# A change to a kernel

A Trainium2 kernel in raw Bass. Each change is traced through the code before it is run; then its result is given, and at the end why.

## The inputs

From the reference program:

~~~python
D_MODEL = 1024
BATCH = 1
SEQ = 1024
DEPTH = 2
DEC_BATCH = 8
DEC_SEQ = 1
PAST_LEN = 8192
PAGE_SIZE = 128
N_EVEN = (DEPTH + 1) // 2
N_ODD = DEPTH // 2
S5_WIDTH = D_MODEL // 2
S5_GROUP = 16
S5_GROUPS = S5_WIDTH // S5_GROUP
S5_STATE = 64
MLA_HEADS = 16
MLA_NOPE = 64
MLA_ROPE = 32
MLA_V = 64
MLA_Q_LORA = 384
MLA_KV_LORA = 256
MLA_THETA = 10000.0
MLA_SCALE = 1.0 / math.sqrt(MLA_NOPE + MLA_ROPE)
SWA_HEADS = 16
SWA_KV_HEADS = 4
SWA_HD = 64
SWA_GQ = SWA_HEADS // SWA_KV_HEADS
WINDOW = 128
ROT_DIM = SWA_HD // 4
ROPE_THETA = 500000.0
SWA_SCALE = 1.0 / math.sqrt(SWA_HD)
D_FF = 2816
CONV_W = 3
EPS = 1e-6
NEG = -1e30
Q_BLOCK = 128
EVEN_IN = S5_WIDTH + MLA_Q_LORA + MLA_KV_LORA + MLA_ROPE
EVEN_MIX = S5_WIDTH + MLA_HEADS * MLA_V
ODD_IN = (SWA_HEADS + 2 * SWA_KV_HEADS) * SWA_HD
ODD_MIX = SWA_HEADS * SWA_HD
kernel_name = 'hybrid_s5_mla_swa_convffn_step'
~~~

The reference program's inputs, by name, type and shape:

~~~text
x_prompt: float32 [1, 1024, 1024]
x_sample: float32 [8, 1, 1024]
page_table: int32 [8, 64]
state_s5_re: float32 [1, 8, 32, 64]
state_s5_im: float32 [1, 8, 32, 64]
cache_mla_ckv: float32 [1, 640, 128, 256]
cache_mla_krope: float32 [1, 640, 128, 32]
cache_swa_k: float32 [1, 8, 128, 4, 64]
cache_swa_v: float32 [1, 8, 128, 4, 64]
state_ffn_conv: float32 [2, 8, 2, 2816]
norm_mix: float32 [2, 1024]
norm_ffn: float32 [2, 1024]
final_norm: float32 [1024]
e_w_in: float32 [1, 1024, 1184]
e_s5_lam_re: float32 [1, 32, 64]
e_s5_lam_im: float32 [1, 32, 64]
e_s5_log_dt: float32 [1, 32]
e_s5_b_re: float32 [1, 32, 64, 16]
e_s5_b_im: float32 [1, 32, 64, 16]
e_s5_c_re: float32 [1, 32, 16, 64]
e_s5_c_im: float32 [1, 32, 16, 64]
e_s5_d: float32 [1, 512]
e_s5_w_glu: float32 [1, 512, 512]
e_s5_b_glu: float32 [1, 512]
e_q_norm: float32 [1, 384]
e_w_uq: float32 [1, 384, 16, 96]
e_kv_norm: float32 [1, 256]
e_w_uk: float32 [1, 256, 16, 64]
e_w_uv: float32 [1, 256, 16, 64]
e_w_out: float32 [1, 1536, 1024]
o_w_in: float32 [1, 1024, 1536]
o_sinks: float32 [1, 16]
o_w_out: float32 [1, 1024, 1024]
f_w_gate: float32 [2, 1024, 2816]
f_w_up: float32 [2, 1024, 2816]
f_conv_w: float32 [2, 3, 2816]
f_conv_b: float32 [2, 2816]
f_w_down: float32 [2, 2816, 1024]
~~~

## The kernel

This version passes the check below. Parts that the changes do not touch are left out, as marked.

~~~python
import math
from contextlib import ExitStack
import numpy as np
import concourse.bass as bass
from concourse import mybir
F32 = mybir.dt.float32
F32R = mybir.dt.float32r
I32 = mybir.dt.int32
ALU = mybir.AluOpType
ACT = mybir.ActivationFunctionType
AX = mybir.AxisListType.X
P = 128
D = 1024
KD = D // P
T = 1024
NS = 8
NT = T + NS
TT = NT // 3
# ... lines 19 to 28 left out
H = 16
NOPE, ROPE, DV = 64, 32, 64
KVH, HD = 4, 64
# ... lines 32 to 36 left out
SWA_SCALE = 1.0 / float(np.sqrt(HD))
MAGIC = 12582912.0
class Chain:
    def __init__(self, eng, sem, start):
        self.eng, self.sem, self.n, self.local = eng, sem, start, 0
    def mark(self, ins):
        self.n = self.n + 1
        self.local += 1
        ins.then_inc(self.sem, 1)
    def settle(self):
        self.eng.wait_ge(self.sem, self.n)
    def link(self, ins):
        self.mark(ins)
        self.settle()
    def enter(self, i, per):
        self.base, self.local = self.n, 0
        self.n = self.base + i * per
    def leave(self, count, per):
        assert self.local == per, (self.local, per)
        self.n = self.base + count * per
class Slabs:
    def __init__(self, nc, sb, sem, ones):
        self.nc, self.ones = nc, ones
        self.raw = sb("slab_raw", [P, 2, KD, P])
# ... lines 61 to 64 left out
        self.split_done = [sem(f"slab_split_done{s}") for s in range(2)]
# ... lines 66 to 68 left out
        self.rows = 0
    def take(self, pairs):
        n = self.used
        self.used += pairs
        return n
    def load(self, sp, s, n, kc, src):
        sp.wait_ge(self.split_done[s], n + 1)
        sp.dma_start(self.raw[:, s, 0:kc, :], src).then_inc(self.raw_in[s], 16)
# ... lines 77 to 84 left out
    def split(self, pool, s, n, kc):
        nc, raw = self.nc, self.raw[:, s, 0:kc, :]
        hi = self.hi[:, s, 0:kc, :]
        pool.wait_ge(self.raw_in[s], (n + self.rows) * 16 + 16)
        pool.wait_ge(self.mm_done[s], n + 1)
        one = self.ones[:, 0:1].unsqueeze(2).broadcast_to((P, kc, P))
        nc.gpsimd.tensor_tensor(hi, raw, one, ALU.mult).then_inc(self.hi_done[s], 1)
        pool.wait_ge(self.hi_done[s], n + 1)
        nc.gpsimd.tensor_tensor(self.lo[:, s, 0:kc, :], raw, hi.bitcast(F32),
                                ALU.subtract).then_inc(self.split_done[s], 1)
    def products(self, pe, s, n, kc, x_hi, x_lo, before=()):
# ... lines 96 to 108 left out
def build(nc, A, O):
    with ExitStack() as outer:
        def scope(ctx):
            def sb(name, shape, dt=F32):
                return ctx.enter_context(nc.sbuf_tensor("sb_" + name, shape, dt))
            def ps(name, shape, dt=F32):
                return ctx.enter_context(nc.psum_tensor("ps_" + name, shape, dt))
            return sb, ps
        def sem(name):
            return outer.enter_context(nc.semaphore(name))
        osb, _ = scope(outer)
        const_in = sem("const_in")
        ones = osb("ones", [P, P])
        slabs = Slabs(nc, osb, sem, ones)
        ident = osb("ident", [P, P])
# ... lines 124 to 134 left out
        dve_chain, act_chain = sem("dve_chain"), sem("act_chain")
        chain_at = {"dve": 0, "act": 0}
        V = nc.vector
# ... lines 138 to 142 left out
            def _(sp):
                sp.dma_start(ident[:, :], A["ident"]).then_inc(const_in, 16)
                sp.dma_start(swap16[:, :], A["swap16"]).then_inc(const_in, 16)
                sp.dma_start(gains[:, :], A["gains"]).then_inc(const_in, 16)
                sp.dma_start(gq[:, :], A["gq"]).then_inc(const_in, 16)
                sp.wait_ge(const_in, CONST_LOADS * 16)
            @block.vector
            def _(dve):
                nc.vector.memset(ones[:, :], 1.0)
                nc.vector.memset(eps[:, :], EPS)
                for s in range(2):
                    dve.sem_inc(slabs.split_done[s], 1)
                    dve.sem_inc(slabs.mm_done[s], 1)
                    dve.sem_inc(slabs.free[s], 1)
# ... lines 157 to 207 left out
        par, vec, halfpi = small("s5_par", [P, 3, NTILE5]), small("s5_vec", [P, 12, NTILE5]), small("s5_halfpi", [P, 1])
# ... lines 209 to 218 left out
        with ExitStack() as ctx:
# ... lines 220 to 237 left out
            with nc.Block() as block:
# ... lines 239 to 258 left out
                def _(pool):
                    with pool.Fori(0, 5) as i:
                        for s in range(2):
                            slabs.split(pool, s, i + n0, KD)
# ... lines 263 to 314 left out
                def _(dve):
# ... lines 316 to 344 left out
                    def double(j, n0, n1):
# ... lines 346 to 348 left out
                        c0, s0 = tab[:, 0, :, n0:n1], tab[:, 1, :, n0:n1]
# ... lines 350 to 431 left out
        zsb, _ = scope(mid)
# ... lines 433 to 452 left out
        mask = rotary.enter_context(nc.sbuf_tensor("sb_mla_mask", [P, 2, P], F32))
# ... lines 454 to 459 left out
        with ExitStack() as ctx:
# ... lines 461 to 484 left out
            with nc.Block() as block:
                @block.sync
                def _(sp):
                    sp.dma_start(bg[:, :], A["s5_bglu"]).then_inc(glu_in, 16)
                    sp.wait_ge(ca_done, 1)
                    sp.dma_start(wg, A["s5_wglu"].rearrange("m p k c -> p m k c")).then_inc(glu_in, 16)
                    sp.wait_ge(hs_done, 1)
                    store(sp, O["s5_s"].rearrange("r p s n -> p r s n"), hs[:, :, :, :])
                    sp.wait_ge(fin_done, 1)
                    store(sp, O["s5_p"].rearrange("r p s -> p r s"), sp_out[:, :, :])
                    sp.wait_ge(out_sem, stores[0])
                @block.tensor
                def _(pe):
                    MM = nc.tensor.matmul
# ... lines 499 to 611 left out
                def _(dve):
# ... lines 613 to 659 left out
                    c0, c1 = over(czw[:, 0], 4), over(czw[:, 1], 4)
# ... lines 661 to 746 left out
                def _(sp):
                    sp.dma_start(rot[:, :, :], A["rot_mla"]).then_inc(rot_in, 16)
                    fetch_heads(sp, 0)
                    sp.dma_start(mask[:, :, :], A["masks"]).then_inc(mask_in, 16)
                @block.tensor
                def _(pe):
                    pe.wait_ge(glu_in, 32)
                    for m in range(4):
                        if m >= 2:
                            pe.wait_ge(gate_done, 7 + m - 1)
                        for t in range(3):
                            for k in range(4):
                                last_mm = nc.tensor.matmul(out[:, m % 2, t, 0:TT], wg[:, m, k, :],
                                                           mix5[:, k, t * TT:(t + 1) * TT], start=k == 0, stop=k == 3)
                        last_mm.then_inc(mm_done, 1)
                @block.scalar
                def _(act):
                    for c in range(5):
                        cols = slice(0, LAT_COLS[c])
                        nc.scalar.copy(lat_hi[c][:, cols], z[:, 4 + c, cols]).then_inc(gate_done, 1)
                    act.wait_ge(mla_in, 32)
                    nc.scalar.copy(wq_hi[:, :, :], wq[:, :, :]).then_inc(gate_done, 1)
                    nc.scalar.copy(wkv_hi[:, :, :], wkv[:, :, :]).then_inc(gate_done, 1)
                    act.wait_ge(glu_in, 32)
                    for m in range(4):
                        act.wait_ge(mm_done, m + 1)
                        nc.scalar.activation(gate[:, m, :].rearrange("p (a b) -> p a b", a=3), out[:, m % 2, :, 0:TT],
                                             ACT.Sigmoid, bias=bg[:, m:m + 1]).then_inc(gate_done, 1)
                @block.vector
                def _(dve):
                    for c in range(5):
                        cols = slice(0, LAT_COLS[c])
                        dve.wait_ge(gate_done, c + 1)
                        V.tensor_tensor(lat_lo[:, c, cols], z[:, 4 + c, cols], lat_hi[c][:, cols].bitcast(F32), ALU.subtract)
                    for q, (lo_w, w, hi_w) in enumerate(((wq_lo, wq, wq_hi), (wkv_lo, wkv, wkv_hi))):
                        dve.wait_ge(gate_done, 6 + q)
                        V.tensor_tensor(lo_w[:, :, :], w[:, :, :], hi_w[:, :, :].bitcast(F32), ALU.subtract)
        HG, QK = 4, NOPE + ROPE
        with ExitStack() as ctx:
# ... lines 786 to 818 left out
            with nc.Block() as block:
                @block.sync
                def _(sp):
                    with sp.Fori(0, 3) as gi:
                        sp.wait_ge(proj, gi * NPROJ + NPROJ)
                        fetch_heads(sp, gi + 1)
                    sp.wait_ge(proj, 4 * NPROJ)
                    sp.wait_ge(dve_ev, 4 * 5)
                    sp.dma_start(wukT[:, :, :], A["w_ukT"]).then_inc(dec_w_in, 16)
                    sp.dma_start(wuv[:, :, :], A["w_uv"]).then_inc(dec_w_in, 16)
                    sp.dma_start(sel[:, :], A["sel"]).then_inc(dec_w_in, 16)
# ... lines 830 to 857 left out
                def _(pe):
                    MM = nc.tensor.matmul
                    with pe.Fori(0, 4) as gi:
# ... lines 861 to 866 left out
                        def queries(tile, b0):
                            rows = slice(tile * P, (tile + 1) * P)
# ... lines 869 to 873 left out
                        def keys(tile, b0):
                            rows = slice(tile * P, (tile + 1) * P)
# ... lines 876 to 1056 left out
        with ExitStack() as ctx:
# ... lines 1058 to 1068 left out
            m_all, l_all = sb("dec_m", [P, NS]), sb("dec_l", [P, NS])
# ... lines 1070 to 1097 left out
            with nc.Block() as block:
                @block.sync
                def _(sp):
                    sp.dma_start(page_row[:, :], A["pages"].rearrange("(o n) p -> o (n p)", o=1)).then_inc(pages_in, 16)
                    sp.wait_ge(pages_in, 16)
                    for w in range(WU):
                        fetch_sp(sp, w)
                @block.tensor
                def _(pe):
                    MM = nc.tensor.matmul
# ... lines 1108 to 1121 left out
                    def own_values():
                        for n in range(NS):
                            for half in range(2):
                                m = MM(bank[0:H, 4 + n // 2, (n % 2) * KVL + half * P:(n % 2) * KVL + (half + 1) * P],
                                       cn[:, half, n, :], ident[:, :], start=True, stop=True)
                        m.then_inc(own_done, 1)
# ... lines 1128 to 1207 left out
                def _(dve):
# ... lines 1209 to 1292 left out
                    nh = lambda ap: ap.rearrange("p (n h) -> p n h", h=H)
# ... lines 1294 to 1302 left out
        GROUPS = (4, 6, 6, 6)
        FIRST = [sum(GROUPS[:q]) for q in range(len(GROUPS))]
        FFN_PAIRS = 4 * len(GROUPS)
# ... lines 1306 to 1363 left out
        def x_act(act, layer, m, gain, n_ffn, highs=()):
# ... lines 1365 to 1419 left out
        def w_sum(dve, at_pair, q):
# ... lines 1421 to 1424 left out
            elif q == 1:
                dve.wait_ge(slabs.raw_in[0], n(16, 16 * W_BEFORE[at_pair.layer] + 16))
                dve.wait_ge(ffn_sum, n(4, 1))
                V.tensor_tensor(wt2[:, :, :], wt[:, :, :], w_gate[0], ALU.subtract).then_inc(ffn_sum, 1)
            elif q == 2:
                dve.wait_ge(ffn_lo, n(7, 2))
                dve.wait_ge(ffn_sum, n(4, 2))
                V.tensor_tensor(wt[:, :, :], wt2[:, :, :], w_gate[1], ALU.subtract).then_inc(ffn_sum, 1)
            else:
                V.tensor_tensor(w_up[0], w_gate[0], w_up[0], ALU.subtract).then_inc(ffn_sum, 1)
# ... lines 1435 to 1447 left out
        def ffn_sp(sp, layer, n):
# ... lines 1449 to 1451 left out
            rows = lambda f, s: A["f_w_gu"][layer, one(f), s].rearrange("a p k m -> p (a k) m")
# ... lines 1453 to 1455 left out
            for s in range(2):
                sp.wait_ge(slabs.split_done[s], n + 1)
                sp.dma_start(slabs.raw[:, s, :, :], rows(0, s)).then_inc(slabs.raw_in[s], 16)
            def next_rows(p):
                for s in range(2):
                    sp.wait_ge(ffn_lo, p.n(7, 6 + s))
                    sp.dma_start(slabs.raw[:, s, :, :], rows(p.f(1), s)).then_inc(slabs.raw_in[s], 16)
# ... lines 1463 to 1488 left out
        def ffn_pool(pool, layer, n):
            slabs.rows += KF
            with pool.Fori(0, KF) as ci:
                p = Pair(layer, 0, ci)
                for q in range(7):
                    pool.wait_ge(ffn_hi, p.n(7, q + 1))
                    nc.gpsimd.tensor_tensor(w_slot(slabs.lo, q), W_FROM[q], w_slot(slabs.hi, q).bitcast(F32),
                                            ALU.subtract).then_inc(ffn_lo, 1)
# ... lines 1497 to 1512 left out
        def ffn_sums(pe, i):
            pe.wait_ge(norm_added, 7 * i + 7)
            for t in range(3):
                nc.tensor.matmul(ffn_sum_at(t), ones[:, :], acc[:, t * TT:(t + 1) * TT], start=True, stop=True).then_inc(norm_sum, 1)
# ... lines 1517 to 1592 left out
        def a_low(dve, layer, grp, k):
            dve.wait_ge(ffn_ahi, layer * KF + FIRST[grp] + k + 1)
            a_h, a_l = (t[:, k, :] for t in g_parts[grp])
            V.tensor_tensor(a_l, g_f32[grp][:, k, :], a_h.bitcast(F32), ALU.subtract).then_inc(ffn_alo, 1)
        def ffn_act(act, layer, n, i):
            bA, bB, bC, bD = ffn_banks()
            def pair(p, kind, held=()):
# ... lines 1600 to 1656 left out
        def ffn_dve(dve, ch, layer, n, i, x, last, count=KD):
            bA, bB, bC, bD = ffn_banks()
            CH = 5
            def pair(p, kind, held=()):
# ... lines 1661 to 1665 left out
                def up_sums():
# ... lines 1667 to 1670 left out
                    V.tensor_tensor(two(vb), two(s1), bC, ALU.subtract).then_inc(ffn_left, 1)
# ... lines 1672 to 1704 left out
                if kind == "first":
# ... lines 1706 to 1712 left out
                    V.tensor_tensor(two(g_half[1]), two(vb), bD, ALU.subtract).then_inc(ffn_left, 1)
# ... lines 1714 to 1788 left out
        m_parts = lambda p, passes: ((mB_hi, mB_lo), (mA_hi, mA_lo))[(passes - 1 - p) % 2]
        z1 = at("z1", 16, [P, 12, NT])
# ... lines 1791 to 1806 stand in the diff
        def out_pe(pe, passes, n, p0):
            for p in range(passes):
                x_hi, x_lo = m_parts(p, passes)
# ... lines 1810 to 1816 left out
        def out_parts(act, src, p, passes, n):
# ... lines 1818 to 1820 left out
            for k in range(4):
                nc.scalar.copy(m_parts(p, passes)[0][:, k, :], src(k)).then_inc(part_hi, 1)
        def out_rests(dve, src, p, passes, p0):
            for k in range(4):
                dve.wait_ge(part_hi, p0 + 4 * p + k + 1)
                m_hi, m_lo = m_parts(p, passes)
                V.tensor_tensor(m_lo[:, k, :], src(k), m_hi[:, k, :].bitcast(F32),
                                ALU.subtract).then_inc(part_lo, 1)
# ... lines 1829 to 1866 left out
        def norm_after(dve, i, gain):
            def after(m):
# ... lines 1869 to 1875 left out
        with ExitStack() as ctx:
            rots, zs, t1 = at("rot_swa", 28, [P, 2, NT]), at("swa_zs", 30, [P, NT]), at("swa_t1", 31, [P, NT])
            _, ps = scope(ctx)
            slabs.out, extra = ps("trunk0_out", [P, 2, 3, 512]), ps("trunk0_extra", [P, 2, 512])
# ... lines 1880 to 1885 stand in the diff
                def _(sp):
                    out_sp(sp, "e_w_out", 3, n_out)
                    ffn_sp(sp, 0, n_ffn)
                    with sp.Fori(0, 2) as i:
                        for s in range(2):
                            slabs.load(sp, s, i + n_in, KD, A["o_w_in"][bass.ds(i * 2 + s + 8, 1)].rearrange("a p k m -> p (a k) m"))
                    sp.wait_ge(slabs.free[0], n_in - 2)
                    sp.dma_start(rots[:, :, :], A["rot_swa"]).then_inc(rots_in, 16)
                    ffn_store(sp, 0)
# ... lines 1895 to 1900 stand in the diff
                    ffn_pool(pool, 0, n_ffn)
                    with pool.Fori(0, 6) as i:
                        for s in range(2):
                            slabs.split(pool, s, i + n_in, KD)
                @block.tensor
                def _(pe):
                    out_pe(pe, 3, n_out, 0)
                    sums = lambda i, *t: lambda: [norm_sums(pe, i, acc, tot, q) for q in t]
                    pair = lambda i: ({**paced(pe, i), 6: lambda: (pe.wait_ge(norm_lo, 8 * (i // 2) + 7), sums(i, 0, 1)())}, {2: sums(i, 2)})
                    ffn_pe(pe, 0, n_ffn, 1)
                    hooks = pair(2)
                    for q in range(12):
                        slabs.products(pe, q % 2, n_in + q // 2, KD, hi, lo, hooks[q] if q < 2 else ())
                        if q in (6, 8):
                            for v in ((0, 1), (2, 3))[q // 8]:
                                if v < 2:
                                    pe.wait_ge(norm_root, 9)
                                    pe.wait_ge(slabs.free[0], n_in + 3)
                                    pe.wait_ge(slabs.free[1], n_in + 3)
# ... lines 1920 to 1941 left out
                def _(dve):
# ... lines 1943 to 1957 left out
                    for q in range(12):
                        t = (q + 8) % 12
                        zt = z1[:, t, :]
                        dve.wait_ge(slabs.mm_done[q % 2], n_in + q // 2 + 2)
# ... lines 1962 to 1968 left out
                    chain_at["dve"] = ch.n
        parts_at[0] = 12
        mix1 = at("mix1", 0, [P, KD, NT])
        with ExitStack() as ctx:
            sb, ps = scope(ctx)
# ... lines 1974 to 1984 stand in the diff
            ident_r = sb("ident_r", [P, P], F32R)
            q_s, k_s, v_s = at("swa_q", 8, [P, 2, 8, P]), at("swa_k", 10, [P, 2, 2, 2 * P]), at("swa_v", 11, [P, 2, 2, KVH * HD])
# ... lines 1987 to 1992 stand in the diff
            exp_done = sem("swa_exp_done")
            t_done = sem("swa_t_done")
# ... lines 1995 to 1999 left out
            def back(n, j, before, d):
                return (n, j - d) if j >= d else None if before is None else (before, UN + j - d)
            def ahead(n, j, after):
                return (n, j + 1) if j + 1 < UN else None if after is None else (after, 0)
# ... lines 2004 to 2011 stand in the diff
                    sp.dma_start(v_s[:, 0, 1, :], vn[:, 0, :]).then_inc(stage_in[0], 16)
                    sp.dma_start(q_s[:, 1], z1[:, 0:8, P:2 * P]).then_inc(stage_in[1], 16)
                    sp.dma_start(k_s[:, 1], z1[:, 8:10, 0:2 * P]).then_inc(stage_in[1], 16)
# ... lines 2015 to 2021 stand in the diff
                            sp.dma_start(q_s[:, s], z1[:, 0:8, bass.ds(i * 2 * P + (s + 2) * P, P)]).then_inc(stage_in[s], 16)
# ... lines 2023 to 2033 stand in the diff
                        if p == 0 and half == 0:
                            pe.wait_ge(stage_in[s], i * 48 + 48)
                        pe.wait_ge(exp_done, i * UN + (j + 1))
                        mk = mask0_r[:, bass.ds(i, 1), :] if s == 0 else mask_r[:, :].unsqueeze(1)
# ... lines 2038 to 2054 left out
                    def values(i, j):
# ... lines 2056 to 2059 left out
                        for kb in range(2):
                            for par, rows in enumerate(par_rows):
                                d0 = p * P + par * HD
# ... lines 2063 to 2078 stand in the diff
                    turn(QB // 2 - 1, UN - 1)
                    values(QB // 2 - 1, UN - 2)
# ... lines 2081 to 2086 stand in the diff
                    def exponential(i, j):
                        act.wait_ge(mx_done, i * UN + (j + 1))
                        act.wait_ge(t_done, i * 2 * UN + (2 * j + 2))
# ... lines 2090 to 2093 left out
                        nc.scalar.activation(es[:, j % 2, :], dsm[:, j % 2, :], ACT.Exp).then_inc(exp_done, 1)
# ... lines 2095 to 2098 left out
                    def outputs(i, j):
                        s, p, half = units[j]
                        c0 = 4 * p + 2 * half
# ... lines 2102 to 2110 stand in the diff
                                outputs(*back(i, j, before, 3))
                    pair(0, None)
                    with act.Fori(0, QB // 2 - 1) as i:
                        pair(i + 1, i)
# ... lines 2115 to 2119 left out
                def _(dve):
                    V = nc.vector
                    ch = Chain(dve, dve_chain, chain_at["dve"])
# ... lines 2123 to 2130 stand in the diff
                        s, p, half = units[j]
                        q = j % 2
                        sink = sinks[:, 8 * p:8 * p + 8].rearrange("p (r h a) -> p r h a", r=2, h=2)[:, :, half, :]
# ... lines 2134 to 2140 left out
                        V.tensor_tensor(heads(dsm), sink, heads(m4), ALU.subtract).then_inc(mx_done, 1)
# ... lines 2142 to 2148 left out
                        m.then_inc(prob_done, 1)
                    def turned(i, j):
# ... lines 2151 to 2157 stand in the diff
                            if ahead(i, j, after):
# ... lines 2159 to 2166 stand in the diff
                        pair(i + 1, i, i + 2)
                        assert ch.local == PER, ch.local
                    ch.n = n0 + (QB // 2 - 2) * PER
                    pair(QB // 2 - 1, QB // 2 - 2, None)
# ... lines 2171 to 2281 stand in the diff
                sem("end_" + q) for q in ("mm", "x", "sq", "acc", "sum", "root", "dg", "spread"))
            thirds = [slice(t * TT, (t + 1) * TT) for t in range(3)]
            TQ = TT // 4
# ... lines 2285 to 2288 left out
            def last_pair(pe, n, gs):
                pe.wait_ge(slabs.split_done[0], n + 2)
                pe.wait_ge(slabs.free[0], n + 1)
                between = {(2, 0, 1): lambda: token_sums(pe, 0), (2, 1, 2): lambda: spread(pe, 0), (2, 1, 4): lambda: token_sums(pe, 1)}
                for s, t in ((0, 0), (0, 1), (1, 0), (1, 1), (0, 2), (1, 2)):
                    if (s, t) == (1, 0):
                        pe.wait_ge(slabs.split_done[1], n + 2)
# ... lines 2296 to 2309 left out
            def token_sums(pe, t):
                pe.wait_ge(end_acc, t + 1)
                for b in range(4):
                    c0 = t * TT + b * TQ
# ... lines 2314 to 2316 left out
            def spread(pe, t):
                pe.wait_ge(end_dg, t + 1)
                nc.tensor.matmul(end_scale(t), ones[0:TQ, :], rstd[0:TQ, thirds[t]], start=True, stop=True).then_inc(end_spread, 1)
# ... lines 2320 to 2326 stand in the diff
                        for k in range(0, KD, 2):
                            sp.wait_ge(y_done, t * KD + k + 2)
                            store(sp, O["y"][k:k + 2, :, thirds[t]].rearrange("k p t -> p k t"), x[:, k:k + 2, thirds[t]])
# ... lines 2330 to 2336 stand in the diff
                    out_pe(pe, 2, n_out, parts_at[0])
                    ffn_pe(pe, 1, n_ffn, 3, last_pair)
# ... lines 2339 to 2355 left out
                def _(dve):
# ... lines 2357 to 2378 left out
                    def factors(t):
# ... lines 2380 to 2382 left out
                        V.tensor_tensor(rstd[0:TQ, thirds[t]].rearrange("p (b t) -> p b t", b=4),
                                        ident[0:TQ, 0:TQ].unsqueeze(1).broadcast_to((TQ, 4, TQ)),
                                        r.unsqueeze(2).broadcast_to((TQ, 4, TQ)), ALU.mult).then_inc(end_dg, 1)
# ... lines 2386 to 2414 left out
def _rotary(width, rows, theta, positions, rotated=None):
# ... lines 2416 to 2422 left out
def _layout(I):
    f = np.float32
    x = np.concatenate([I["x_prompt"][0].T, I["x_sample"][:, 0].T], axis=1)
    A = {"x": x.reshape(KD, P, NT)}
# ... lines 2427 to 2473 left out
    sinks = I["o_sinks"][0]
# ... lines 2475 to 2491 left out
    A = {k: nc.dram_tensor(k, v.shape, _mybir.dt.from_np(v.dtype), kind="ExternalInput").ap() for k, v in arrays.items()}
# ... lines 2493 to 2511 left out
~~~

## The check

Each version is built for the chip and then run in the instruction-level simulator with its race detector on. The run must end, and the outputs must be finite and agree with the reference within bounds. A version can fail by a data race, a semaphore race, a deadlock, NaN or inf, wrong values, a read of memory that it has not written, or a refusal by the build. The simulator fills memory that was never written with NaN and refuses most reads of bytes that still belong to an earlier tile. The race detector takes semaphore waits and drains, with what follows from them, as order. Queue order serves between TensorE's matmuls and transposes, except in the row-tile case below; on another engine it does not order a compute instruction's write after an earlier compute instruction's read, whatever the distance. It also counts as data races, when nothing orders them, two engines on one PSUM bank and 32-partition quadrant, reads included; two matmuls from different row tiles of one tiling mode into one bank and quadrant; and two Pool instructions in which different Q7 cores both read or both write the same 16 partitions, the cores being counted from each operand's start partition. A wait on an engine's compute instruction covers its earlier compute instructions. Most reads of SBUF or PSUM bytes last written under another tensor's name are refused, padding included.

## Change 1, to the kernel above

~~~diff
--- before.py
+++ after.py
@@ -1791,16 +1791,17 @@
         vn = z[:, 8:10, :].rearrange("p a t -> p (a t)")[:, 0:QB * KVH * HD].rearrange("p (q d) -> p q d", q=QB)
         part_hi, part_lo = sem("part_hi"), sem("part_lo")
         parts_at = [0]
-        def out_sp(sp, w, passes, n):
+        def out_sp(sp, w, passes, n, there=0):
             for p in range(passes):
-                with sp.Fori(0, 4) as i:
+                i0 = 0 if p else there
+                with sp.Fori(0, 4 - i0) as i:
                     for s in range(2):
-                        slabs.load(sp, s, i + (n + 4 * p), 4,
-                                   A[w][bass.ds(i * 2 + s, 1), :, 4 * p:4 * p + 4, :].rearrange("a p k m -> p (a k) m"))
-        def out_pool(pool, passes, n):
-            with pool.Fori(0, 4 * passes - 3) as i:
+                        slabs.load(sp, s, i + (n + 4 * p + i0), 4,
+                                   A[w][bass.ds(i * 2 + (s + 2 * i0), 1), :, 4 * p:4 * p + 4, :].rearrange("a p k m -> p (a k) m"))
+        def out_pool(pool, passes, n, there=0):
+            with pool.Fori(0, 4 * passes - 3 - there) as i:
                 for s in range(2):
-                    slabs.split(pool, s, i + n, 4)
+                    slabs.split(pool, s, i + (n + there), 4)
             for q in range(4 * passes - 3, 4 * passes):
                 for s in range(2):
                     slabs.low(pool, s, n + q, 4)
@@ -1880,6 +1881,7 @@
             tot = lambda t: extra[:, t % 2, 0:TT]
             n_out, n_ffn, n_in = slabs.take(12), slabs.take(FFN_PAIRS), slabs.take(6)
             rots_in, vt_done, vt_ev = sem("rots_in"), sem("swa_vt_done"), sem("swa_vt_ev")
+            kT, in1 = slabs.raw, sem("dec1_in")
             swap8 = [q ^ 8 for q in range(32)]
             with nc.Block() as block:
                 @block.sync
@@ -1895,6 +1897,9 @@
                     with sp.Fori(0, 4) as i:
                         for s in range(2):
                             slabs.load(sp, s, i + (n_in + 2), KD, A["o_w_in"][bass.ds(i * 2 + s, 1)].rearrange("a p k m -> p (a k) m"))
+                    for s in range(2):
+                        sp.wait_ge(slabs.split_done[s], n_in + 6 + 1)
+                    sp.dma_start(kT[:, :, :, :], A["swa_kT"]).then_inc(in1, 16)
                 @block.gpsimd
                 def _(pool):
                     out_pool(pool, 3, n_out)
@@ -1974,11 +1979,7 @@
             sb("swa_fence", [P, 28 * NT])
             sinks = sb("sinks", [P, H])
             bank = ps("swa_bank", [P, 8, 512])
-            kT = slabs.raw
-            in1 = sem("dec1_in")
-            prompt = ExitStack()
-            ctx.enter_context(prompt)
-            sb, _ = scope(prompt)
+            n_out = slabs.take(8)
             mask = sb("swa_mask", [P, 2, P])
             mask0 = sb("swa_mask0", [P, 4, 2, P])
             mask_r, mask0_r = sb("swa_mask_r", [P, 2 * P], F32R), sb("swa_mask0_r", [P, 4, 2 * P], F32R)
@@ -1987,6 +1988,15 @@
             prob, probT = at("swa_prob", 12, [P, 2, 4, 2 * P]), at("swa_probT", 14, [P, 2, 2, 4 * P])
             mx, m4, nm, dsm, rs, es, den, rinv = (sb("swa_" + n, [P, 2, 4]) for n in
                                                   ("mx", "m4", "nm", "dsm", "rs", "es", "den", "rinv"))
+            vc = sb("dec1_v", [P, 2, NS, P])
+            NH = NS * H
+            s_sb, snew, m_all, pn, es1, rin = (sb("dec1_" + n, [P, NH]) for n in ("s", "snew", "m", "pn", "es", "rin"))
+            prod, tv, cm = sb("dec1_prod", [P, NS, 2, 4]), sb("dec1_tv", [P, NS, 2, 4]), sb("dec1_cm", [P, 1])
+            dg = sb("dec1_dg", [P, P])
+            pe1, dv1, ac1 = sem("dec1_pe"), sem("dec1_dve"), sem("dec1_act")
+            by = lambda ap: ap.rearrange("p (n g r a) -> p n g r a", n=NS, g=2, r=2)
+            half_rows = (slice(0, 64), slice(64, P))
+            nh = lambda ap: ap.rearrange("p (n h) -> p n h", h=H)
             small_in, stage_in = sem("swa_small_in"), [sem(f"swa_stage_in{s}") for s in range(2)]
             mask_done, zero_done = sem("swa_mask_done"), sem("swa_zero_done")
             s_done, mx_done, prob_done = sem("swa_s_done"), sem("swa_mx_done"), sem("swa_prob_done")
@@ -2004,8 +2014,6 @@
             with nc.Block() as block:
                 @block.sync
                 def _(sp):
-                    for dst, src in ((mask[:, :, :], A["masks"]), (mask0[:, :, :, :], A["masks0"]), (sinks[:, :], A["sinks"])):
-                        sp.dma_start(dst, src).then_inc(small_in, 16)
                     sp.wait_ge(zero_done, 1)
                     sp.dma_start(q_s[:, 0], z1[:, 0:8, 0:P]).then_inc(stage_in[0], 16)
                     sp.dma_start(k_s[:, 0, :, P:2 * P], z1[:, 8:10, 0:P]).then_inc(stage_in[0], 16)
@@ -2015,7 +2023,10 @@
                     sp.dma_start(v_s[:, 1], vn[:, 0:2, :]).then_inc(stage_in[1], 16)
                     store(sp, O["kT"].rearrange("c p t -> p c t"), z1[:, 8:10, T - P:NT])
                     store(sp, O["vT"].rearrange("c p t -> p c t"), z1[:, 10:12, T - P:NT])
-                    sp.dma_start(kT[:, :, :, :], A["swa_kT"]).then_inc(in1, 16)
+                    sp.dma_start(vc[:, :, :, :], A["swa_v"]).then_inc(in1, 16)
+                    sp.wait_ge(pe1, 1)
+                    for s in range(2):
+                        slabs.load(sp, s, n_out, 4, A["o_w_out"][s, :, 0:4, :])
                     with sp.Fori(0, 3) as i:
                         for s in range(2):
                             sp.wait_ge(pv_done, i * UN + (4 * s + 6))
@@ -2023,11 +2034,50 @@
                             sp.dma_start(k_s[:, s], z1[:, 8:10, bass.ds(i * 2 * P + (s + 1) * P, 2 * P)]).then_inc(stage_in[s], 16)
                             sp.dma_start(v_s[:, s], vn[:, bass.ds(i * 2 + (s + 1), 2), :]).then_inc(stage_in[s], 16)
                     sp.wait_ge(out_sem, stores[0])
+                @block.gpsimd
+                def _(pool):
+                    for s in range(2):
+                        slabs.split(pool, s, n_out, 4)
                 @block.tensor
                 def _(pe):
                     MM = nc.tensor.matmul
                     pe.sem_inc(t_done, 4)
                     pe.sem_inc(pv_done, 2)
+                    def own_scores():
+                        pe.wait_ge(in1, 16)
+                        for n in range(NS):
+                            for p in range(2):
+                                for par in range(2):
+                                    c0 = (n * 2 + p) * 4
+                                    m = MM(bank[:, 6 + par, c0:c0 + 4], kT[half_rows[par], p, n, :],
+                                           z1[half_rows[par], 4 * p:4 * p + 4, T + n], start=True, stop=True)
+                        m.then_inc(pe1, 1)
+                        pe.wait_ge(dv1, 1)
+                        for par in range(2):
+                            m = MM(bank[:, 4 + par, 0:64], ones[half_rows[par], :],
+                                   prod[half_rows[par]].rearrange("p n g a -> p (n g a)"), start=True, stop=True)
+                        m.then_inc(pe1, 1)
+                    def own_turned():
+                        pe.wait_ge(dv1, 2)
+                        nc.tensor.transpose(bank[:, 6, 0:P], s_sb[:, :], ident[:, :]).then_inc(pe1, 1)
+                    def own_maximum():
+                        pe.wait_ge(dv1, 3)
+                        MM(bank[:, 7, 0:P], ones[:, :], dg[:, :], start=True, stop=True).then_inc(pe1, 1)
+                    def own_sums():
+                        pe.wait_ge(ac1, 1)
+                        MM(bank[:, 6, 0:P], ones[:, :], s_sb[:, :], start=True, stop=True).then_inc(pe1, 1)
+                    def own_values():
+                        pe.wait_ge(in1, 32)
+                        pe.wait_ge(dv1, 5)
+                        for n in range(NS):
+                            for p in range(2):
+                                for par in range(2):
+                                    c0 = ((n * 2 + p) * 2 + par) * 4
+                                    o0 = (n * 2 + p) * 4
+                                    m = MM(bank[half_rows[par], 7, o0:o0 + 4], vc[:, p, n, par * HD:(par + 1) * HD],
+                                           s_sb[:, c0:c0 + 4], start=True, stop=True)
+                        m.then_inc(pe1, 1)
+                    own_scores()
                     pe.wait_ge(mask_done, 1)
                     def scores(i, j):
                         s, p, half = units[j]
@@ -2063,16 +2113,23 @@
                                 m = MM(bank[rows, 6 + j % 2, 0:2 * P], v_s[:, s, kb, d0:d0 + HD],
                                        probT[:, j % 2, kb, par * 2 * P:(par + 1) * 2 * P], start=kb == 0, stop=kb == 1)
                         m.then_inc(pv_done, 1)
-                    def pair(i, before, after):
+                    def pair(i, before, after, own=()):
                         for j in range(UN):
                             if ahead(i, j, after):
                                 scores(*ahead(i, j, after))
+                            if own and j in (0, 1):
+                                own[j]()
                             if back(i, j, before, 1):
                                 turn(*back(i, j, before, 1))
+                            if own and j == 2:
+                                own[j]()
+                            if own and j == 3:
+                                pe.wait_ge(dv1, 6)
                             if back(i, j, before, 2):
                                 values(*back(i, j, before, 2))
                     scores(0, 0)
-                    pair(0, None, 1)
+                    own_turned()
+                    pair(0, None, 1, (own_maximum, own_sums, own_values))
                     with pe.Fori(0, QB // 2 - 2) as i:
                         pair(i + 1, i, i + 2)
                     pair(QB // 2 - 1, QB // 2 - 2, None)
@@ -2081,6 +2138,8 @@
                     values(QB // 2 - 1, UN - 1)
                 @block.scalar
                 def _(act):
+                    for dst, src in ((mask[:, :, :], A["masks"]), (mask0[:, :, :, :], A["masks0"]), (sinks[:, :], A["sinks"])):
+                        act.dma_start(dst, src).then_inc(small_in, 16)
                     act.sem_inc(exp_done, 2)
                     act.sem_inc(ta_ev, 1)
                     act.sem_inc(o_ev, 2)
@@ -2102,9 +2161,16 @@
                         act.wait_ge(pv_done, i * UN + (j + 3))
                         nc.scalar.copy(mix1[:, c0:c0 + 2, bass.ds(i * 2 * P + s * P, P)],
                                        bank[:, 6 + j % 2, 0:2 * P].rearrange("p (a q) -> p a q", a=2)).then_inc(o_ev, 1)
+                    def own_exponentials():
+                        act.wait_ge(dv1, 4)
+                        for buf in (s_sb, pn, es1):
+                            m = nc.scalar.activation(buf[:, :], buf[:, :], ACT.Exp)
+                        m.then_inc(ac1, 1)
                     def pair(i, before):
                         for j in range(UN):
                             exponential(i, j)
+                            if before is None and j == 0:
+                                own_exponentials()
                             if back(i, j, before, 1):
                                 turned(*back(i, j, before, 1))
                             if back(i, j, before, 3):
@@ -2123,8 +2189,12 @@
                     dve.sem_inc(td_ev, 1)
                     V.memset(k_s[:, 0, :, 0:P], 0.0)
                     V.memset(v_s[:, 0, 0, :], 0.0).then_inc(zero_done, 1)
+                    for p in range(2):
+                        m = V.tensor_tensor(prod[:, :, p, :], z1[:, 4 * p:4 * p + 4, T:NT].rearrange("p a n -> p n a"),
+                                            z1[:, 8 + p, T:NT].unsqueeze(2).broadcast_to((P, NS, 4)), ALU.mult)
+                    m.then_inc(dv1, 1)
+                    V.tensor_copy(ident_r[:, :], ident[:, :])
                     dve.wait_ge(small_in, 48)
-                    V.tensor_copy(ident_r[:, :], ident[:, :])
                     V.tensor_copy(mask_r[:, :], mask.rearrange("p a k -> p (a k)"))
                     V.tensor_copy(mask0_r[:, :, :], mask0.rearrange("p i a k -> p i (a k)")).then_inc(mask_done, 1)
                     def maximum(i, j):
@@ -2151,7 +2221,52 @@
                         dve.wait_ge(t_done, i * 2 * UN + (2 * j + 6))
                         dve.wait_ge(pv_done, i * UN + (j + 1))
                         V.tensor_copy(probT[:, j % 2, 1, :], bank[:, 5, :]).then_inc(td_ev, 1)
-                    def pair(i, before, after):
+                    sink = sinks[:, :].unsqueeze(1).broadcast_to((P, NS, H))
+                    def own_copies():
+                        dve.wait_ge(pe1, 1)
+                        for par in range(2):
+                            m = V.tensor_copy(by(s_sb[:, :])[:, :, :, par, :],
+                                              bank[:, 6 + par, 0:64].rearrange("p (n g a) -> p n g a", n=NS, g=2))
+                        m.then_inc(dv1, 1)
+                        dve.wait_ge(pe1, 2)
+                        for par in range(2):
+                            m = V.tensor_scalar(by(snew[:, :])[:, :, :, par, :], bank[:, 4 + par, 0:64]
+                                                .rearrange("p (n g a) -> p n g a", n=NS, g=2), SWA_SCALE, None, ALU.mult)
+                        ch.link(m)
+                        V.tensor_tensor(nh(m_all[:, :]), nh(snew[:, :]), sink, ALU.max)
+                    def own_columns():
+                        dve.wait_ge(pe1, 3)
+                        ch.link(V.tensor_reduce(cm[:, :], bank[:, 6, 0:P], AX, ALU.max))
+                        V.tensor_scalar(dg[:, :], ident[:, :], cm[:, 0:1], None, ALU.mult).then_inc(dv1, 1)
+                    def own_shifts():
+                        dve.wait_ge(pe1, 4)
+                        ch.link(V.scalar_tensor_tensor(out=m_all[:, :], in0=bank[:, 7, 0:P], scalar=SWA_SCALE, in1=m_all[:, :],
+                                                       op0=ALU.mult, op1=ALU.max))
+                        V.scalar_tensor_tensor(out=s_sb[:, :], in0=s_sb[:, :], scalar=SWA_SCALE, in1=m_all[:, :],
+                                               op0=ALU.mult, op1=ALU.subtract)
+                        V.tensor_tensor(pn[:, :], snew[:, :], m_all[:, :], ALU.subtract)
+                        V.tensor_tensor(nh(es1[:, :]), sink, nh(m_all[:, :]), ALU.subtract).then_inc(dv1, 1)
+                    def own_factors():
+                        dve.wait_ge(pe1, 5)
+                        dve.wait_ge(ac1, 1)
+                        ch.link(V.tensor_tensor(es1[:, :], es1[:, :], pn[:, :], ALU.add))
+                        ch.link(V.tensor_tensor(rin[:, :], es1[:, :], bank[:, 6, 0:P], ALU.add))
+                        ch.link(V.reciprocal(rin[:, :], rin[:, :]))
+                        V.tensor_tensor(s_sb[:, :], s_sb[:, :], rin[:, :], ALU.mult).then_inc(dv1, 1)
+                        ch.link(V.tensor_tensor(pn[:, :], pn[:, :], rin[:, :], ALU.mult))
+                        for par, rows in enumerate(half_rows):
+                            for p in range(2):
+                                m = V.tensor_tensor(tv[rows, :, p, :], by(pn[rows, :])[:, :, p, par, :],
+                                                    z1[rows, 10 + p, T:NT].unsqueeze(2).broadcast_to((64, NS, 4)), ALU.mult)
+                        ch.mark(m)
+                    def own_outputs():
+                        ch.settle()
+                        dve.wait_ge(pe1, 6)
+                        for p in range(2):
+                            m = V.tensor_tensor(mix1[:, 4 * p:4 * p + 4, T:NT].rearrange("p a n -> p n a"), tv[:, :, p, :],
+                                                bank[:, 7, 0:64].rearrange("p (n g a) -> p n g a", n=NS, g=2)[:, :, p, :], ALU.add)
+                        m.then_inc(dv1, 1)
+                    def pair(i, before, after, own=()):
                         for j in range(UN):
                             if back(i, j, before, 1):
                                 normalise(*back(i, j, before, 1))
@@ -2159,8 +2274,12 @@
                                 maximum(*ahead(i, j, after))
                             if back(i, j, before, 1):
                                 turned(*back(i, j, before, 1))
+                            if own and j < 3:
+                                own[j]()
+                    own_copies()
                     maximum(0, 0)
-                    pair(0, None, 1)
+                    own_columns()
+                    pair(0, None, 1, (own_shifts, own_factors, own_outputs))
                     n0, PER = ch.n, UN * 4
                     with dve.Fori(0, QB // 2 - 2) as i:
                         ch.n, ch.local = n0 + i * PER, 0
@@ -2171,111 +2290,12 @@
                     normalise(QB // 2 - 1, UN - 1)
                     turned(QB // 2 - 1, UN - 1)
                     chain_at["dve"] = ch.n
-            prompt.close()
-            sb, _ = scope(ctx)
-            vc = sb("dec1_v", [P, 2, NS, P])
-            NH = NS * H
-            s_sb, snew, m_all, pn, es1, rin = (sb("dec1_" + n, [P, NH]) for n in ("s", "snew", "m", "pn", "es", "rin"))
-            prod, tv, cm = sb("dec1_prod", [P, NS, 2, 4]), sb("dec1_tv", [P, NS, 2, 4]), sb("dec1_cm", [P, 1])
-            dg = sb("dec1_dg", [P, P])
-            pe1, dv1, ac1 = sem("dec1_pe"), sem("dec1_dve"), sem("dec1_act")
-            by = lambda ap: ap.rearrange("p (n g r a) -> p n g r a", n=NS, g=2, r=2)
-            half_rows = (slice(0, 64), slice(64, P))
-            with nc.Block() as block:
-                @block.sync
-                def _(sp):
-                    sp.dma_start(vc[:, :, :, :], A["swa_v"]).then_inc(in1, 16)
-                @block.tensor
-                def _(pe):
-                    MM = nc.tensor.matmul
-                    pe.wait_ge(in1, 16)
-                    for n in range(NS):
-                        for p in range(2):
-                            for par in range(2):
-                                c0 = (n * 2 + p) * 4
-                                m = MM(bank[:, par, c0:c0 + 4], kT[half_rows[par], p, n, :],
-                                       z1[half_rows[par], 4 * p:4 * p + 4, T + n], start=True, stop=True)
-                    m.then_inc(pe1, 1)
-                    pe.wait_ge(dv1, 1)
-                    for par in range(2):
-                        m = MM(bank[:, 6 + par, 0:64], ones[half_rows[par], :],
-                               prod[half_rows[par]].rearrange("p n g a -> p (n g a)"), start=True, stop=True)
-                    m.then_inc(pe1, 1)
-                    pe.wait_ge(dv1, 2)
-                    nc.tensor.transpose(bank[:, 2, 0:P], s_sb[:, :], ident[:, :]).then_inc(pe1, 1)
-                    pe.wait_ge(dv1, 3)
-                    MM(bank[:, 3, 0:P], ones[:, :], dg[:, :], start=True, stop=True).then_inc(pe1, 1)
-                    pe.wait_ge(ac1, 1)
-                    MM(bank[:, 4, 0:P], ones[:, :], s_sb[:, :], start=True, stop=True).then_inc(pe1, 1)
-                    pe.wait_ge(in1, 32)
-                    pe.wait_ge(dv1, 5)
-                    for n in range(NS):
-                        for p in range(2):
-                            for par in range(2):
-                                c0 = ((n * 2 + p) * 2 + par) * 4
-                                o0 = (n * 2 + p) * 4
-                                m = MM(bank[half_rows[par], 5, o0:o0 + 4], vc[:, p, n, par * HD:(par + 1) * HD],
-                                       s_sb[:, c0:c0 + 4], start=True, stop=True)
-                    m.then_inc(pe1, 1)
-                @block.scalar
-                def _(act):
-                    act.wait_ge(dv1, 4)
-                    for buf in (s_sb, pn, es1):
-                        m = nc.scalar.activation(buf[:, :], buf[:, :], ACT.Exp)
-                    m.then_inc(ac1, 1)
-                @block.vector
-                def _(dve):
-                    V = nc.vector
-                    ch = Chain(dve, dve_chain, chain_at["dve"])
-                    for p in range(2):
-                        m = V.tensor_tensor(prod[:, :, p, :], z1[:, 4 * p:4 * p + 4, T:NT].rearrange("p a n -> p n a"),
-                                            z1[:, 8 + p, T:NT].unsqueeze(2).broadcast_to((P, NS, 4)), ALU.mult)
-                    m.then_inc(dv1, 1)
-                    dve.wait_ge(pe1, 1)
-                    for par in range(2):
-                        m = V.tensor_copy(by(s_sb[:, :])[:, :, :, par, :], bank[:, par, 0:64].rearrange("p (n g a) -> p n g a", n=NS, g=2))
-                    m.then_inc(dv1, 1)
-                    dve.wait_ge(pe1, 2)
-                    for par in range(2):
-                        m = V.tensor_scalar(by(snew[:, :])[:, :, :, par, :], bank[:, 6 + par, 0:64]
-                                            .rearrange("p (n g a) -> p n g a", n=NS, g=2), SWA_SCALE, None, ALU.mult)
-                    ch.link(m)
-                    sink = sinks[:, :].unsqueeze(1).broadcast_to((P, NS, H))
-                    nh = lambda ap: ap.rearrange("p (n h) -> p n h", h=H)
-                    ch.link(V.tensor_tensor(nh(m_all[:, :]), nh(snew[:, :]), sink, ALU.max))
-                    dve.wait_ge(pe1, 3)
-                    ch.link(V.tensor_reduce(cm[:, :], bank[:, 2, 0:P], AX, ALU.max))
-                    V.tensor_scalar(dg[:, :], ident[:, :], cm[:, 0:1], None, ALU.mult).then_inc(dv1, 1)
-                    dve.wait_ge(pe1, 4)
-                    ch.link(V.scalar_tensor_tensor(out=m_all[:, :], in0=bank[:, 3, 0:P], scalar=SWA_SCALE, in1=m_all[:, :],
-                                                   op0=ALU.mult, op1=ALU.max))
-                    V.scalar_tensor_tensor(out=s_sb[:, :], in0=s_sb[:, :], scalar=SWA_SCALE, in1=m_all[:, :],
-                                           op0=ALU.mult, op1=ALU.subtract)
-                    V.tensor_tensor(pn[:, :], snew[:, :], m_all[:, :], ALU.subtract)
-                    V.tensor_tensor(nh(es1[:, :]), sink, nh(m_all[:, :]), ALU.subtract).then_inc(dv1, 1)
-                    dve.wait_ge(pe1, 5)
-                    dve.wait_ge(ac1, 1)
-                    ch.link(V.tensor_tensor(es1[:, :], es1[:, :], pn[:, :], ALU.add))
-                    ch.link(V.tensor_tensor(rin[:, :], es1[:, :], bank[:, 4, 0:P], ALU.add))
-                    ch.link(V.reciprocal(rin[:, :], rin[:, :]))
-                    V.tensor_tensor(s_sb[:, :], s_sb[:, :], rin[:, :], ALU.mult).then_inc(dv1, 1)
-                    ch.link(V.tensor_tensor(pn[:, :], pn[:, :], rin[:, :], ALU.mult))
-                    for par, rows in enumerate(half_rows):
-                        for p in range(2):
-                            m = V.tensor_tensor(tv[rows, :, p, :], by(pn[rows, :])[:, :, p, par, :],
-                                                z1[rows, 10 + p, T:NT].unsqueeze(2).broadcast_to((64, NS, 4)), ALU.mult)
-                    ch.link(m)
-                    dve.wait_ge(pe1, 6)
-                    for p in range(2):
-                        V.tensor_tensor(mix1[:, 4 * p:4 * p + 4, T:NT].rearrange("p a n -> p n a"), tv[:, :, p, :],
-                                        bank[:, 5, 0:64].rearrange("p (n g a) -> p n g a", n=NS, g=2)[:, :, p, :], ALU.add)
-                    chain_at["dve"] = ch.n
         src1 = (lambda k: mix1[:, k, :], lambda k: mix1[:, 4 + k, :])
         with ExitStack() as ctx:
             _, ps = scope(ctx)
             slabs.out, extra = ps("trunk1_out", [P, 2, 3, 512]), ps("trunk1_extra", [P, 2, 512])
             tot = lambda t: extra[:, t % 2, 0:TT]
-            n_out, n_ffn = slabs.take(8), slabs.take(FFN_PAIRS)
+            n_ffn = slabs.take(FFN_PAIRS)
             n_end = slabs.used
             y_done = sem("y_done")
             end_mm, end_x, end_sq, end_acc, end_sum, end_root, end_dg, end_spread = (
@@ -2320,7 +2340,7 @@
             with nc.Block() as block:
                 @block.sync
                 def _(sp):
-                    out_sp(sp, "o_w_out", 2, n_out)
+                    out_sp(sp, "o_w_out", 2, n_out, 1)
                     ffn_sp(sp, 1, n_ffn)
                     ffn_store(sp, 1)
                     for t in range(3):
@@ -2330,7 +2350,7 @@
                     sp.wait_ge(out_sem, stores[0])
                 @block.gpsimd
                 def _(pool):
-                    out_pool(pool, 2, n_out)
+                    out_pool(pool, 2, n_out, 1)
                     ffn_pool(pool, 1, n_ffn)
                 @block.tensor
                 def _(pe):
~~~

### Trace

1. Hunks in order.
 - `out_sp`/`out_pool` gain `there`: the first `there` pairs of pass 0 are skipped (`slabs.raw`, `raw_in`, `split_done`).
 - Trunk0: `kT = slabs.raw` and `in1` are created, and SP loads `swa_kT` after `split_done[s] >= n_in + 7`.
 - SWA scope: `prompt` is gone, `n_out = slabs.take(8)` moves up, and the `dec1_*` buffers live beside the masks.
 - SP: mask loads leave for the ACT queue. `vc`, a wait on `pe1 >= 1` and two slab loads are added.
 - Pool: two splits. PE: `own_scores` to `own_values` on banks 4 to 7. ACT: `own_exponentials`. DVE: `prod`, then `own_copies` to `own_outputs`.
 - The separate decode block is deleted, and trunk1 passes `there=1`.

2. Slab counts. Trunk0 loads 2+4 = 6 pairs from `n_in` and splits 6. Each `split_done[s]` starts at 1, so after the last split it is `n_in + 7`, which is the value awaited before kT. That increment sits on the second Pool instruction, after `hi_done`, so both reads of `raw` are over. `n_out` is `n_in + 6`, and the early load waits `split_done >= n_out + 1`, the same value. That alone would not protect kT from being overwritten; `sp.wait_ge(pe1, 1)` does, because `pe1` reaches 1 at the last kT matmul of `own_scores`, and those matmuls are the only readers of kT.

3. The remaining pairs. Pass 0: `i0=1`, three trips, indices n+1..n+3, source `i*2 + s + 2` = 2..7. Pass 1: n+4.., source from 0. Pool: formerly five splits n..n+4; now n in the SWA block and four, n+1..n+4, then `low` for 5..7. `raw_in` waits use `slabs.rows`, which grows in `ffn_pool`. The early split is built after layer 0's call and before layer 1's, as the old one was. The kT load increments `in1`, not `raw_in`. `A["o_w_out"][s, :, 0:4, :]` has shape [128,4,128], matching `raw[:, s, 0:4, :]`. `mm_done >= n_out + 1` is the level that DVE's own wait names for q=11 (`n_in + 5 + 2`). Closed.

4. Does `in1 >= 16` certainly mean kT? kT is issued at the end of trunk0's SP stream; vc increments the same semaphore later, after `zero_done`. No line waits for kT before vc is issued. The Trainium skill's DMA page warns that two DMAs in flight on one semaphore can fill the count between them. The removed code had the same shape: kT in one block, vc in the next, PE waiting 16 and then 32. What the end of a Block orders is not printed. In the new order kT still has the block end, the stage loads and the stores ahead of vc. The relation is unchanged in kind but less distant in time, so a risk stays open.

5. PSUM, first part. `own_scores` puts row tile `par` into bank 6+par; the new-key sums go to 4+par. Two row tiles never share a bank. `own_turned` overwrites bank 6 after `dv1 >= 2`, which DVE raises on its last copy from 6 and 7. DVE reads 4 and 5 after `pe1 >= 2`. `own_maximum` writes bank 7 after `dv1 >= 3`, raised in `own_columns`, which also follows the reads of 4 and 5. The first `turn`, which refills 4 and 5, is `turn(0,0)` at j=1, after `own_maximum`. The bank lines of `scores` are left out; the visible uses put turns on 4/5 and values on 6/7.

6. PSUM, second part. `own_sums` writes bank 6 after `ac1 >= 1`. ACT raised that after `dv1 >= 4`, past the reads of 6 and 7. `own_values` writes bank 7 after `dv1 >= 5`, which follows DVE's read of bank 7 (`own_shifts`) and bank 6 (`rin`). At j=2 `values(0,0)` then writes bank 6: covered by that same wait. At j=3 `pe.wait_ge(dv1, 6)` precedes `values(0,1)` on bank 7, after `own_outputs` read it. ACT's `outputs` on 6/7 wait `pv_done` from those values. No bank is shared without an order.

7. Deadlock by hand.
 - DVE does zero, `prod` (dv1=1), the masks, `own_copies` (dv1=2). PE's `own_scores` needs only `in1` and dv1=1, then `mask_done`, then `scores(0,0)`, then `own_turned`.
 - DVE `maximum(0,0)` uses `scores(0,0)`; `own_columns` uses pe1=3 and gives dv1=3.
 - PE j=0: `scores(0,1)` (`exp_done` starts at 2), `own_maximum` (pe1=4). DVE j=0: `maximum(0,1)`, `own_shifts` (dv1=4).
 - ACT: `exponential(0,0)` needs `mx_done` 1 and `t_done` 2 (starts at 4), then `own_exponentials`.
 - PE j=1: `scores(0,2)` needs `exp_done` 3, given before the own exponentials; `own_sums`; `turn(0,0)`. DVE j=1: normalise, maximum, `turned(0,0)`, `own_factors` (dv1=5).
 - PE j=2: `scores(0,3)`, `turn(0,1)`, `own_values` (pe1=6). DVE j=2 ends with `own_outputs` (dv1=6). PE j=3 passes.
 ACT's `exponential(0,1)` needs `t_done` 4, already there. No cycle.

8. DVE hazards. The `m_all` maximum lost its `ch.link`. Is it read early? `own_columns` links a later reduce, and a wait on an instruction covers earlier ones, before `own_shifts` reads `m_all`. `s_sb` copies are covered by the link on the `snew` scaling. `s_sb` is rewritten after PE's transpose (pe1=3), after `own_sums` (pe1=5). `pn` is rewritten after the linked sum that read it. `tv` is marked and settled in `own_outputs`. The extra links raise `ch.n` only before `n0 = ch.n`, and `ch.local` is reset in the loop, so `UN * 4` holds. A local `sink` in `maximum` does not disturb the outer one.

9. Writers and legality. ACT issues plain DMAs on its HWDGE queue; `small_in` is still awaited at its full 48 before masks or sinks are read. `ident_r` reads only `ident`. `own_outputs` writes `mix1` columns T:NT; ACT's outputs write columns below T. Each `dec1_*` buffer is written before its first read. GpSimd touches only slab SBUF and `ones`.

10. Space. The coexisting decode buffers come to about 12.3 KB (vc 8192, six of 512, dg 512, prod and tv 256 each, cm). The total cannot be formed, since the allocations of the outer scope are left out. The fence of 28*NT floats is 115,584 bytes, so nothing visible shows an overflow.

11. Forecast. Bank reuse, counts and the interleaving all close. The riskiest new access is the slab load over kT, closed by `sp.wait_ge(pe1, 1)`. The shared `in1` and the unseen space total are the remaining doubts, neither shown to fail. A pass is expected.

Verdict before the run: it passes the check (chance of passing: 75 in 100).

### Result

The version failed with a semaphore race.

~~~text
SemaphoreRace: SP (I-17408) increments semaphore 229:dec1_in from 16 to 32 and is not ordered after PE (I-17501)'s wait for it >= 16, which can be met by SP (I-13072) (incremented it to 16) and also by this update: on hardware the wait may pass after either.
~~~

## Trying a fix

Step 4 left this open: SP I-13072, likely the `kT` load, raises `dec1_in` to 16, and SP I-17408, the `vc` load, to 32 without following PE I-17501's `in1 >= 16` wait. Issuing `vc` after SP's existing `pe1 >= 1` wait supplies that order.

~~~diff
--- before.py
+++ after.py
@@ -2024,6 +2024,6 @@
                     store(sp, O["kT"].rearrange("c p t -> p c t"), z1[:, 8:10, T - P:NT])
                     store(sp, O["vT"].rearrange("c p t -> p c t"), z1[:, 10:12, T - P:NT])
+                    sp.wait_ge(pe1, 1)
                     sp.dma_start(vc[:, :, :, :], A["swa_v"]).then_inc(in1, 16)
-                    sp.wait_ge(pe1, 1)
                     for s in range(2):
                         slabs.load(sp, s, n_out, 4, A["o_w_out"][s, :, 0:4, :])
~~~

`pe1` first rises at the last kT matmul of `own_scores`, after PE's `in1 >= 16` wait, so the `vc` increment now follows that wait. `own_scores` needs only `kT` of the two loads, so no cycle arises; `own_values` still waits for 32. No count, semaphore or allocation is added. What remains is a fault behind this one, in left-out bank lines or the early slab pair; steps 5 to 8 close the printed ones. Chance of passing: 86 in 100.

The patched version passed the check.

The run confirms that the reordered pair removes the race, and the check found no second fault behind it; the patched version was not run on a chip. The patch cures the fault: the `vc` increment now follows PE's wait. It gives up the chance for `vc` to load while `own_scores` runs; a semaphore of its own for `vc`, awaited in `own_values`, would keep that overlap, but it was not tried. The try calls I-13072 only likely the `kT` load; the diff creates `in1` and prints just two lines that raise it, `kT` first and `vc` second, which fits the message's 16 and 32.

## Why change 1 failed

For a wait for at least a count, an uncounted increment is safe when it is ordered after the wait, or after the increments that the wait counted. Here it was neither: `zero_done` and the stage loads say nothing of PE's wait, and issuing kT first does not mean that it has landed first. What protected the version before the change is not shown by the run.

The DMA page of the Trainium skill says that the later of two DMAs in flight on one semaphore can fill the count before the earlier has fully landed. If kT were still in flight, PE could read stale kT.

The trace in hindsight. Step 4 asked the right question, quoted the warning and then left it as "a risk stays open". It excused the change because "the removed code had the same shape" and "the relation is unchanged in kind". The likeness cleared nothing, and it was incomplete. In the removed code SP issued the loop's stage loads after kT and, before vc, waited on `pv_done`, which PE raises after its `stage_in` waits; in the new code SP awaits no DMA issued after kT before it issues vc. The run does not show whether that difference is why the old version passed. The block end, which step 4 leaned on, lies between kT and vc in the failing version too, and the race was reported all the same.

Step 2 credited `sp.wait_ge(pe1, 1)` with protecting kT's bytes, correctly, but did not try it on the semaphore: it stood one line below the vc load. Step 11 then called the shared `in1` a doubt not shown to fail. The patched version keeps the bank use and counts that steps 5 to 8 traced, and it passed.

To carry over. When two DMAs raise one semaphore and a wait names the first total, find the line that orders the second DMA's issue after that wait or after the first DMA's completion; an order between the two issues is not enough.
